# A change to a kernel

A Trainium2 kernel in raw Bass. Each change is traced through the code before it is run; then its result is given, and at the end why.

## The inputs

From the reference program:

~~~python
D_MODEL = 1024
BATCH = 1
SEQ = 1024
DEPTH = 2
DEC_BATCH = 8
DEC_SEQ = 16
PAST_LEN = 256
CHUNK = 64
META = 16
N_HEADS = 16
HEAD_DIM = 64
N_KV_A = 2
WINDOW = 128
WIN_CHUNKS = WINDOW // CHUNK
N_KV_B = 1
N_IDX_HEADS = 8
IDX_DIM = 64
TOPK_MAX = 256
Q_BLOCK = 128
D_FF = 2816
CONV_W = 3
NUM_BUCKETS = 32
MAX_DISTANCE = 128
EPS = 1e-6
N_A = (DEPTH + 1) // 2
N_B = DEPTH // 2
QKV_A = (N_HEADS + 2 * N_KV_A) * HEAD_DIM
QKV_B = (N_HEADS + 2 * N_KV_B) * HEAD_DIM
IN_B = QKV_B + N_IDX_HEADS * IDX_DIM + IDX_DIM + N_IDX_HEADS
SPLIT_B = (N_HEADS * HEAD_DIM, (N_HEADS + N_KV_B) * HEAD_DIM, QKV_B,
           QKV_B + N_IDX_HEADS * IDX_DIM, QKV_B + N_IDX_HEADS * IDX_DIM + IDX_DIM)
kernel_name = "hybrid_swa_sink_dsa_convffn_stream_step"
_drawn_inputs = setup_inputs
def setup_inputs(seed: int = 0) -> dict:
    key = jax.random.key(seed)
    ks = jax.random.split(key, 32)
    f32 = jnp.float32
    nbuf = min(WINDOW, PAST_LEN)
    def nrm(k, shape, scale=1.0):
        return jax.random.normal(k, shape, f32) * scale
    return {
        "x_prompt": nrm(ks[0], (BATCH, SEQ, D_MODEL)),
        "x_sample": nrm(ks[1], (DEC_BATCH, DEC_SEQ, D_MODEL)),
        "cache_meta_k_a": nrm(ks[2], (N_A, DEC_BATCH, META, N_KV_A, HEAD_DIM)),
        "cache_meta_v_a": nrm(ks[3], (N_A, DEC_BATCH, META, N_KV_A, HEAD_DIM)),
        "cache_win_k_a": nrm(ks[4], (N_A, DEC_BATCH, nbuf, N_KV_A, HEAD_DIM)),
        "cache_win_v_a": nrm(ks[5], (N_A, DEC_BATCH, nbuf, N_KV_A, HEAD_DIM)),
        "cache_meta_k_b": nrm(ks[6], (N_B, DEC_BATCH, META, N_KV_B, HEAD_DIM)),
        "cache_meta_v_b": nrm(ks[7], (N_B, DEC_BATCH, META, N_KV_B, HEAD_DIM)),
        "cache_k_b": nrm(ks[8], (N_B, DEC_BATCH, PAST_LEN, N_KV_B, HEAD_DIM)),
        "cache_v_b": nrm(ks[9], (N_B, DEC_BATCH, PAST_LEN, N_KV_B, HEAD_DIM)),
        "cache_kidx_b": nrm(ks[10], (N_B, DEC_BATCH, PAST_LEN, IDX_DIM)),
        "state_conv": nrm(ks[11], (DEPTH, DEC_BATCH, CONV_W - 1, D_FF)),
        "meta_tokens": nrm(ks[12], (META, D_MODEL)),
        "rpe_table": nrm(ks[13], (NUM_BUCKETS, N_HEADS), 0.5),
        "g_attn": 1.0 + nrm(ks[14], (DEPTH, D_MODEL), 0.01),
        "g_ffn": 1.0 + nrm(ks[15], (DEPTH, D_MODEL), 0.01),
        "g_final": 1.0 + nrm(ks[16], (D_MODEL,), 0.01),
        "w_qkv_a": nrm(ks[17], (N_A, D_MODEL, QKV_A), D_MODEL ** -0.5),
        "sinks_a": nrm(ks[18], (N_A, N_HEADS), 0.5),
        "w_o_a": nrm(ks[19], (N_A, N_HEADS * HEAD_DIM, D_MODEL), (N_HEADS * HEAD_DIM) ** -0.5),
        "w_in_b": nrm(ks[20], (N_B, D_MODEL, IN_B), D_MODEL ** -0.5),
        "w_o_b": nrm(ks[21], (N_B, N_HEADS * HEAD_DIM, D_MODEL), (N_HEADS * HEAD_DIM) ** -0.5),
        "w_gate": nrm(ks[22], (DEPTH, D_MODEL, D_FF), D_MODEL ** -0.5),
        "w_up": nrm(ks[23], (DEPTH, D_MODEL, D_FF), D_MODEL ** -0.5),
        "conv_w": nrm(ks[24], (DEPTH, CONV_W, D_FF), CONV_W ** -0.5),
        "conv_b": nrm(ks[25], (DEPTH, D_FF), 0.01),
        "w_down": nrm(ks[26], (DEPTH, D_FF, D_MODEL), D_FF ** -0.5),
    }
def setup_inputs(seed=0):
    import zlib
    import numpy as np
    out = dict(_drawn_inputs(seed))
    spreads = {}
    factors = {'g_attn': 2.943, 'g_ffn': 2.876, 'g_final': 5.714, 'sinks_a': 7.798, 'conv_b': 3.336}
    for name, (base, spread) in spreads.items():
        noise = np.random.default_rng([zlib.crc32(name.encode()), seed]).standard_normal(out[name].shape)
        drawn = base * np.exp(spread * noise) if base else spread * noise
        out[name] = __import__('jax').numpy.asarray(drawn.astype(out[name].dtype))
    for name, factor in factors.items():
        out[name] = (out[name] * factor).astype(out[name].dtype)
    return out
~~~

## The kernel

This version passes the check below. Parts that the changes do not touch are left out, as marked.

~~~python
from contextlib import ExitStack
import numpy as np
import concourse.bass as bass
from concourse import mybir
F32 = mybir.dt.float32
F32R = mybir.dt.float32r
I32 = mybir.dt.int32
I16 = mybir.dt.int16
U16 = mybir.dt.uint16
BF16 = mybir.dt.bfloat16
ALU = mybir.AluOpType
ACT = mybir.ActivationFunctionType
# ... lines 13 to 15 left out
META = 16
# ... lines 17 to 44 left out
BAND = 2 * P
FLEN = 384
SUB = DEC_BATCH * (2 + DEC_SEQ)
CW = META + BAND
# ... lines 49 to 79 left out
def build(nc, a, out):
    with ExitStack() as ctx:
        def sem(name):
            return ctx.enter_context(nc.semaphore(name))
# ... lines 84 to 114 left out
        small = sb("small", [P, 64])
        rs_f = sb("final_scale", [P, 9])
        kth_c = sb("kth", [P, 4, 7])
        row15 = small[:, 0:HEADS]
# ... lines 119 to 196 left out
        tb = [psum(f"ps_tr{i}", [P, 512]) for i in range(2)]
# ... lines 198 to 233 left out
        for kind, c0, n in proj_a:
# ... lines 235 to 243 left out
        for i, (kind, c0, n) in enumerate(proj_b):
# ... lines 245 to 254 left out
        def last_job(c):
            def after_norm(base, i):
                return base + i
# ... lines 258 to 268 left out
        def ffn_job(base, i):
            if i < 4:
                return base + i
            it, k = divmod(i - 4, 6)
            jb = base + 4 + 12 * it
# ... lines 274 to 328 left out
        def plan_groups(layer, j0, v0):
            at, load, j, v = [], {"dve": 0.0, "act": 0.0}, j0, v0
            for n in range(NU + LAG):
                step = []
                if n + 2 < NU and is_stream(n + 2) and UNITS[n + 2]["b"] >= 0:
                    step.append({"keys": n + 2, "w": 320 if layer == 0 else 272, "blocks": [], "last": False})
# ... lines 335 to 338 left out
                if n >= LAG:
                    for blocks in block_groups(layer, n - LAG):
                        step.append({"keys": None, "u": n - LAG, "blocks": blocks, "w": P * len(blocks), "last": "rinv" in blocks})
                for g in step:
# ... lines 343 to 350 left out
                for k, g in enumerate([g for g in step if g["keys"] is None]):
                    g["first"] = k == 0
                at.append(step)
# ... lines 354 to 358 left out
        BY_V = {g["v"]: g for at in AT for step in at for g in step if g["keys"] is None}
        UNIT_GROUPS = [[[g for step in at for g in step if g["keys"] is None and g["u"] == i] for i in range(NU)] for at in AT]
        KEY_GROUP = [{g["keys"]: g for step in at for g in step if g["keys"] is not None} for at in AT]
# ... lines 362 to 439 left out
                        for r in range(2):
                            ops.append(("far", r))
                    for r in range(2):
                        if layer and t == 7:
                            ops.append(("meta", r))
                        ops.append(("near", r))
                    free[layer].append(dict(last))
                    got = {}
                    for op in ops:
                        count += 1
                        got[op] = count
                        if not wide:
                            last[i % 2] = count
                        elif op[0] == "meta":
                            last["m"] = count
                        elif op[0] == "near":
                            last[1] = count
                        else:
                            last[0] = count
                            if far_keys(t) > 512:
                                last[1] = count
                    got["end"] = count
                    red[layer].append(got)
            return red, free
        RED, FREE = reductions()
        def score_counts():
            got, count = [[], []], 0
            for layer in range(2):
                for i in range(NU):
                    t = UNITS[i]["t"]
                    two = layer and t is not None and 3 <= t < 6
                    got[layer].append((count + 1, count + (2 if two else 1)))
                    count = got[layer][-1][1]
            return got
        SC = score_counts()
        parked = sem("residual_parked")
        ki_dup = sem("index_keys_both_halves")
        ki_in = [sem(f"index_keys_in{i}") for i in range(DEC_BATCH)]
        tos_in = sem("to_stream_in")
        wi_out = sem("index_weights_out")
        wi_in = sem("index_weights_in")
        kth_in = sem("kth_in")
        ix_raw = sem("index_products_done")
        ix_relu = sem("index_relu_done")
        ix_acc = sem("index_scores_added")
        ix_sum = sem("index_stream_summed")
        ix_sraw = sem("index_stream_products_done")
        ix_srelu = sem("index_stream_relu_done")
# ... lines 488 to 493 stand in the diff
        p_scaled = sem("projections_scaled")
        masks = sem("masks_done")
        kb_dup = sem("k_b_both_halves")
        sbb_in = sem("stream_bias_b_in")
        bb_in = sem("bias_band_b_in")
        kb_in = sem("stream_b_keys_in")
        vb_in = sem("stream_b_values_in")
        mask_in = sem("stream_b_mask_in")
        zb = sem("zeros_b")
        back = [sem(f"residual_back{i}") for i in range(KT)]
        gf_in = sem("final_gain_in")
        fin_scaled = sem("final_first_half_scaled")
        kdup = sem("k_both_halves")
        ca_in = sem("bias_band_in")
        ca_done = sem("bias_band_masked")
        sb_in = sem("stream_bias_in")
        sa_in = [sem("stream_keys_in0"), sem("stream_keys_in1")]
        sv_in = [sem("stream_values_in0"), sem("stream_values_in1")]
        pad_done = sem("attention_pad_zeroed")
        ctx_out = sem("conv_context_stores")
        p_sc = sem("pair_scores_done")
        p_red = sem("pair_reduction_done")
        p_q = sem("stream_queries_staged")
        sv_zero = sem("stream_values_zeroed")
        first_in = sem("first_tile_bias_in")
        p_exp = sem("pair_probs_done")
        p_rinv = sem("pair_row_sum_inverse_done")
        p_wide = sem("pair_inverse_repeated")
        p_tr = sem("pair_probs_transposed")
        p_ev = [sem("pair_probs_out0"), sem("pair_probs_out1")]
        p_pv = sem("pair_values_done")
        p_ohi = sem("pair_output_hi_done")
        p_out = sem("pair_output_lo_done")
        p_mul = sem("pair_output_scaled")
        p_sink = sem("pair_sinks_set")
        p_comb = sem("pair_bias_plus_mask_done")
        vbd_zero = sem("meta_values_zeroed")
        vbd_in = sem("meta_values_in")
        kbd_done = sem("meta_keys_done")
        srow = sb("sink_rows", [P, 2, 3])
        s_srow = sem("sink_rows_done")
        def kt_a(g):
            return x4["kt0"] if g == 0 else x4["kt1"]
        N_CONST = 6 + 2 + 2 + 32
        NORM_G = (0, 2, 1, 3, 4)
        gul_done = sem("hidden_lo_done")
        guh_done = sem("hidden_hi_done")
        conv_step = sem("conv_step")
# ... lines 542 to 546 left out
        def wait_at(eng, s, value, per, i):
            if i is None:
                eng.wait_ge(s, value)
            else:
                eng.wait_ge(s, value + per * i)
                eng.nop(nofuse=True)
# ... lines 553 to 573 left out
        def ffn_dve(dve, l, j0):
# ... lines 575 to 614 left out
            def up(F, u, j, i):
# ... lines 616 to 630 left out
                dve.tensor_tensor(x3["gu_lo"][:, u, :], gb[:], x3["gu_hi"][:, u, :].bitcast(F32),
                                  ALU.subtract).then_inc(gul_done, 1)
# ... lines 633 to 643 left out
            def take_ctx(gi0):
                for gi in (gi0, gi0 + 1):
# ... lines 646 to 648 left out
                    dve.tensor_copy(x3["ctx_rows"][:, 4 * gi * P:4 * gi * P + n], tb[g % 2][0:18, 0:n]).then_inc(tr_out[g % 2], 1)
# ... lines 650 to 653 left out
                residual(dve, l, jb + 2, 1, i)
                tap_next(F, 0, 1, i)
                residual(dve, l, jb + 3, 2, i)
                tap_next(F, 0, 2, i)
                for m in range(3, KT):
                    residual(dve, l, jb + 1 + m, m, i)
                ctx(0)
                up(F, 0, jb + 9, i)
                ctx(2)
                gate(F + 1, 1, jb + 10, i)
                up(F + 1, 1, jb + 11, i)
                ctx(4)
            with dve.Fori(0, FT // 2 - 2) as i:
                pair(F0 + 2, jb, i, lambda gi: None)
            pair(F0 + FT - 2, jb + 12 * (FT // 2 - 2), None, take_ctx)
        IX = [(i, t, p) for i in range(IDX_HEADS // 2) for t in range(2, QT) for p in range(2)]
        NIX = len(IX)
        IXC = []
        for i in range(IDX_HEADS // 2):
            for t in range(2, QT):
                w = P * (t + 1)
                parts = 1 if w <= 512 else 2
                for c in range(parts):
                    IXC.append({"i": i, "t": t, "c0": c * w // parts, "c1": (c + 1) * w // parts,
                                "unit": (QT - 2) * i + t - 2, "last": c == parts - 1})
        NIXC = len(IXC)
        half, half_c = NIX // 2, NIXC // 2
        def relu_done(n):
            return 2 * next(m for m, x in enumerate(IXC) if x["last"] and x["unit"] == n // 2) + n % 2 + 1
        wi_scale = HD ** -0.5 * IDX_HEADS ** -0.5
        def search_cols(c):
            if c < 6:
                o = sc_off[c + 2]
                return hreg["scm"][:, o + META:o + width_b(c + 2)]
            return hreg["sc_s"][:, 0:PAST + DEC_SEQ]
        def high_half(c):
            return search_cols(c).bitcast(I16)[:, 1::2]
        def low_half(c):
            return search_cols(c).bitcast(U16)[:, 0::2]
        def low_kept(c):
            n = search_cols(c).shape[1]
            if c < 4:
                o = sum(P * (i + 3) for i in range(c))
                return hreg["low_keep"][:].rearrange("p a n -> p (a n)").bitcast(U16)[:, o:o + n]
            if c < 6:
                o = 1024 * (5 - c)
                return x4["ki_old"][:].rearrange("p b a n -> p (b a n)").bitcast(U16)[:, o:o + n]
            return x4["ki_spare"][:].bitcast(U16)[:, 0:n]
# ... lines 702 to 714 stand in the diff
            return (x4["ki_old"] if b < 4 else x3["ki_new"])[:, b % 4, :, :]
        J_MIX = J_PB + 3
        MIX = half_c // 2
        assert J_MIX % 2 == 1
        MIXED = 3 * MIX
        def ix_bank(m, p):
            if m >= MIXED:
                return far[p][:, 512 * (m % 2):512 * (m % 2) + 512]
            return tb[p][:] if m % 2 == 0 else ps[m >= MIX][:, p, :]
        def stream_bank(b):
            return po if b % 2 == 0 else tb[0]
        def stream_behind(m):
            b = m - MIXED - 2
            return b if 0 <= b < DEC_BATCH else None
        def mask_b(t):
            if t < 2:
                return hreg["m01"][:, 144 * t:144 * t + width_b(t)]
            return hreg["scm"][:, sc_off[t]:sc_off[t] + width_b(t)]
        block = ctx.enter_context(nc.Block())
        @block.sync
        def _(sp):
            def load_w(c):
                if c >= 2:
                    sp.wait_ge(w_split, c - 1)
                src = chunk_src[c]
                n = src.shape[2]
                sp.dma_start(raw[c % 2][:, :, 0:n], src).then_inc(w_raw[c % 2], 16)
            def down_rows(l, f):
                return a["w_down"][l][bass.ds(f * P, P), :].rearrange("p (m n) -> p m n", m=KT)
            def load_ffn(l, c0):
                gate, up = a["w_gate"][l], a["w_up"][l]
                def one(c, src, lo):
                    sp.wait_ge(w_split, lo)
                    sp.dma_start(raw[c % 2][:], src).then_inc(w_raw[c % 2], 16)
                for c, w, f in ((0, gate, 0), (1, up, 0), (2, gate, 1), (3, up, 1)):
                    one(c0 + c, w_cols(w, f * P, P), c0 + c - 1)
                with sp.Fori(0, FT // 2 - 1) as i:
                    f = 2 * i + 2
                    srcs = [gate[:, bass.ds(f * P, P)], None, None, up[:, bass.ds(f * P, P)],
                            gate[:, bass.ds(f * P + P, P)], up[:, bass.ds(f * P + P, P)]]
                    for k, src in enumerate(srcs):
                        if k in (1, 2):
                            src = down_rows(l, 2 * i + k - 1)
                        else:
                            src = src.rearrange("(k p) n -> p k n", p=P)
                        one(c0 + 4 + k, src, c0 + 4 + k - 1 + 6 * i)
                for k in range(2):
                    one(c0 + 64 + k, a["w_down"][l][(FT - 2 + k) * P:(FT - 1 + k) * P, :]
# ... lines 763 to 931 left out
            def load_stream(b):
# ... lines 933 to 939 left out
                else:
                    sp.wait_ge(srch, STREAM_MASKS)
# ... lines 942 to 962 left out
            sp.wait_ge(srch, SRCH_OPS + len(MASK_STEPS))
# ... lines 964 to 983 left out
        def _(pool):
            def split(c, n=P, waits=None):
# ... lines 986 to 990 left out
                pool.tensor_tensor(wlo[c % 3][:, :, 0:n], raw[c % 2][:, :, 0:n],
                                   whi[c % 3][:, :, 0:n].bitcast(F32), ALU.subtract).then_inc(w_split, 1)
# ... lines 993 to 1000 left out
            def split_ffn(c0, m):
# ... lines 1002 to 1005 left out
                with pool.Fori(0, FT // 2 - 1) as i:
                    for k in range(6):
# ... lines 1008 to 1017 left out
                        pool.tensor_tensor(wlo[c % 3][:], raw[c % 2][:], whi[c % 3][:].bitcast(F32),
                                           ALU.subtract).then_inc(w_split, 1)
                for c in range(c0 + 64, c0 + 66):
                    split(c)
            def split_output(layer, i):
# ... lines 1023 to 1033 left out
                pool.tensor_tensor(dst(XL), o, dst(OH).bitcast(F32), ALU.subtract).then_inc(p_out, 1)
# ... lines 1035 to 1041 left out
            def set_sinks(i):
# ... lines 1043 to 1046 left out
                if u["b"] is None:
                    c0, step = (0, 545) if u["t"] else (128, 289)
                    src = sinkn[:, 2 * u["pr"]:2 * u["pr"] + 2]
                else:
                    c0, step = 0, 2 * unit_width(0, i) + 1
                    src = srow[:, :, 2]
                pool.tensor_copy(x12["xa"][:, i % 3, c0:c0 + step + 1:step], src).then_inc(p_sink, 1)
# ... lines 1054 to 1064 left out
            def add_masks(i):
# ... lines 1066 to 1075 left out
                if t >= 2:
                    pool.wait_ge(srch, tile_masks(t))
                if t == 0:
                    pool.tensor_copy(comb[:, BAND:BAND + 2 * META].rearrange("p (a n) -> p a n", a=2), two[:, :, P - META:P])
                    dst = comb[:, P:P + 320].rearrange("p (a n) -> p a n", a=2)[:, :, 0:P]
                    bias, mask = two[:, :, P:BAND], mask_b(0)[:, META:META + P]
                else:
                    dst = bass.AP(tensor=comb.tensor, offset=comb.offset, ap=[list(comb.ap[0]), [BAND + 2 * META, 2], [1, BAND]])
                    bias, mask = two, mask_b(t)[:, META + far_keys(t):META + far_keys(t) + BAND]
                pool.tensor_tensor(dst, bias, mask.unsqueeze(1).to_broadcast([P, 2, mask.shape[1]]), ALU.add).then_inc(p_comb, 1)
# ... lines 1086 to 1121 left out
            for i, (kind, c0, n) in enumerate(proj_b):
# ... lines 1123 to 1163 left out
        def _(pe):
# ... lines 1165 to 1197 left out
            def square_sum(m, g):
# ... lines 1199 to 1201 left out
                for i in range(NCH):
                    if i == 2:
                        pe.wait_ge(ss_out, 3 * m + 1)
                    pe.matmul(tb[i % 2][:, 0:CH], mean_w[:], x4["acc"][:, i * CH:(i + 1) * CH],
# ... lines 1206 to 1280 left out
            def ctx_transposes(l, g0, gi0):
                pe.wait_ge(conv_step, 3 * FT * l + 3 * min(4 * gi0 + 8, FT))
                for gi in (gi0, gi0 + 1):
                    tr_free(g0 + gi)
                    for f in range(4 * gi, min(4 * gi + 4, FT)):
                        mm = pe.transpose(tb[(g0 + gi) % 2][0:18, (f - 4 * gi) * P:(f - 4 * gi + 1) * P], cs[:, f, :], ident[:])
# ... lines 1287 to 1291 left out
            def prompt(layer, lead, scores, keys, values, meta_values):
                def transposes(g):
# ... lines 1294 to 1299 left out
                    for k, b in enumerate(g["blocks"]):
                        if b == "rinv" and i >= WIDE:
                            pe.wait_ge(p_wide, wide(layer, i))
                            mm = pe.transpose(tb[j % 2][:, P * k:P * (k + 1)],
                                              inverse(layer, i).rearrange("p r d -> p (r d)"), ident[:])
                        elif b == "rinv":
                            pe.wait_ge(p_rinv, NU * layer + i + 1)
                            for r in range(2):
                                mm = pe.matmul(tb[j % 2][HD * r:HD * (r + 1), P * k:P * (k + 1)],
                                               stat(2, i, r).to_broadcast([P, HD]), ident[:], start=True, stop=True)
                        else:
                            c = meta_col(layer, i) if b == "meta" else xcol(layer, i, *b)
                            mm = pe.transpose(tb[j % 2][:, P * k:P * (k + 1)], x[:, c:c + P], ident[:])
# ... lines 1313 to 1375 left out
            for k in range(KT):
                mm = pe.transpose(tb[0][:, k * 5:(k + 1) * 5], x3["grow"][:, k * P:(k + 1) * P], ident[0:5, 0:5])
            mm.then_inc(pe_tr, 1)
            for g in range(1, G_X):
                tt, kk = divmod(g - 1, 2)
                if kk == 0:
                    pe.wait_ge(x_in[tt], 16)
                tr_free(g)
                for i in range(4):
                    k = 4 * kk + i
                    if tt < 9:
                        mm = pe.transpose(tb[g % 2][:, i * P:(i + 1) * P], x12["x_in"][:, tt, k * P:(k + 1) * P], ident[:])
                    else:
                        mm = pe.transpose(tb[g % 2][:, i * META:(i + 1) * META], x12["m_in"][:, k * P:(k + 1) * P], ident[0:META, 0:META])
                mm.then_inc(pe_tr, 1)
            def constants():
                pe.wait_ge(const_in, 16 * N_CONST)
                for l in range(2):
                    g = G_X + l
                    tr_free(g)
                    for f in range(FT):
                        mm = pe.transpose(tb[g % 2][:, f * 20:(f + 1) * 20], x3["crow"][:, l, f * P:(f + 1) * P], ident[0:20, 0:20])
# ... lines 1398 to 1400 left out
                pe.matmul(tb[g % 2][0:HEADS, 0:FLEN], x3["tab"][:], x3["bsel"][:], start=True, stop=True).then_inc(pe_tr, 1)
# ... lines 1402 to 1405 left out
            for i, (kind, _, n) in enumerate(proj_a):
# ... lines 1407 to 1413 left out
            for gi in range(2):
                g = G_KV_A + gi
                tr_free(g)
                for i in range(4):
                    mm = pe.transpose(tb[g % 2][:, i * P:(i + 1) * P], x4["vf"][:, cols(4 * gi + i)], ident[:])
# ... lines 1419 to 1421 left out
            pe.transpose(tb[g % 2][:, 0:P], x4["vf"][:, 0:P], ident[:])
            pe.transpose(tb[g % 2][:, P:2 * P], x4["vf"][:, MAIN:MAIN + SAMPLE], ident[:]).then_inc(pe_tr, 1)
            g = G_KV_A + 3
            tr_free(g)
            for i, c in enumerate((cols(QT - 1), slice(MAIN, MAIN + SAMPLE), slice(0, P))):
                for kv in range(KV_A):
                    mm = pe.transpose(tb[g % 2][:, i * P + kv * HD:i * P + (kv + 1) * HD], kt_a(kv)[64:128, c], ident[64:128, 64:128])
            mm.then_inc(pe_tr, 1)
            def keys_a(g):
# ... lines 1431 to 1434 left out
                for kv in range(KV_A):
                    d = slice(HD * kv, HD * (kv + 1))
                    for src, rows, c in ((x12["sa_k"], P, 0), (x12["sa_kc"], 32, P)):
                        for p in range(2):
                            mm = pe.matmul(tb[j % 2][HD * p:HD * (p + 1), 160 * kv + c:160 * kv + c + rows],
# ... lines 1440 to 1491 left out
            for par in range(2):
                g = G_KI + par
                tr_free(g)
                for i, tt in enumerate((range(0, 5), range(5, 9))[par]):
                    c = cols(tt) if tt < 8 else slice(MAIN, MAIN + SAMPLE)
                    mm = pe.transpose(tb[g % 2][:, 72 * i:72 * (i + 1)], x4["kit"][0:72, c], ident[0:72, 0:72])
                mm.then_inc(pe_tr, 1)
            def cached(b):
# ... lines 1500 to 1502 left out
                for i in range(2):
                    mm = pe.transpose(tb[g % 2][:, P * i:P * (i + 1)], ki_cached(b)[:, i, :], ident[:])
# ... lines 1505 to 1564 left out
            for gi in range(3):
# ... lines 1566 to 1571 left out
                for i in range(4 if gi < 2 else 2):
                    tt = 4 * gi + i
                    c = cols(tt) if tt < 8 else slice(MAIN, MAIN + SAMPLE) if tt == 8 else slice(0, P)
                    mm = pe.transpose(tb[1][:, P * i:P * (i + 1)], x4["kt2"][:, c], ident[:])
# ... lines 1576 to 1578 left out
            def keys_b(g):
# ... lines 1580 to 1582 left out
                for src, rows, c in ((hreg["sb_k"][:, 0, :], P, 0), (hreg["sb_k"][:, 1, :], P, P), (hreg["sb_kc"][:], META, PAST)):
                    for p in range(2):
                        mm = pe.matmul(tb[j % 2][HD * p:HD * (p + 1), c:c + rows], src, ident[0:rows, 0:rows], start=True, stop=True)
# ... lines 1586 to 1650 left out
            def lead_b():
                pe.wait_ge(w_split, C_WOB + 1)
                pe.wait_ge(cand_new, CAND["low"] + S2 - 2)
# ... lines 1654 to 1664 left out
            def turn_final(gi):
                g = G_FIN + gi
                kk, tt = divmod(gi, 9)
                c = cols(tt) if tt < 8 else slice(MAIN, MAIN + SAMPLE)
                tr_free(g)
                for i in range(4):
                    mm = pe.transpose(tb[g % 2][:, P * i:P * (i + 1)], h[:, 4 * kk + i, c], ident[:])
# ... lines 1672 to 1683 left out
        def take_rows(eng, copy, g):
            eng.wait_ge(pe_tr, g + 1)
            bank = tb[g % 2]
            if g == 0:
                src, dst = bank[:, 0:40].rearrange("p (k n) -> p k n", k=KT), gT[:]
            elif g < G_X:
                tt, kk = divmod(g - 1, 2)
                if tt < 9:
                    c = cols(tt) if tt < 8 else slice(MAIN, MAIN + SAMPLE)
                    src, dst = bank[:, :].rearrange("p (k n) -> p k n", k=4), h[:, 4 * kk:4 * kk + 4, c]
                else:
                    src = bank[:, 0:4 * META].rearrange("p (k n) -> p k n", k=4)
                    dst = h[:, 4 * kk:4 * kk + 4, 0:META]
# ... lines 1697 to 1701 left out
        def take_pair_probs(eng, copy, layer, g):
            j, bank, w = g["j"], tb[g["j"] % 2], g["w"]
# ... lines 1704 to 1718 left out
        def take_kv_a(eng, copy, g):
            eng.wait_ge(pe_tr, g + 1)
            i = g - G_KV_A
            bank = tb[g % 2]
# ... lines 1723 to 1732 left out
        def _(act):
            def copy(dst, src, scale=1.0):
                return act.activation(dst, src, ACT.Copy, scale=scale)
            def norm(m, j_prev):
# ... lines 1737 to 1753 left out
                for i in range(NCH if m < 4 else 0):
                    act.wait_ge(ss_done, 3 * m + i + 1)
                    act.activation(R[:, i * CH:(i + 1) * CH], tb[i % 2][:, 0:CH], ACT.Sqrt, bias=eps[:, 0:1]).then_inc(ss_out, 1)
            def prompt(layer):
# ... lines 1758 to 1761 left out
                def probs(i, r):
# ... lines 1763 to 1767 left out
                    act.activation(x, x, ACT.Exp, bias=stat(0, i, r), scale=-1.0, accum_out=stat(1, i, r)).then_inc(p_exp, 1)
# ... lines 1769 to 1800 left out
            act.wait_ge(parked, 16)
            def take_cached(b):
                g = G_KIS + b
                act.wait_ge(pe_tr, g + 1)
                copy(x3["kit_s"][:, b, :], tb[g % 2][:, 0:PAST]).then_inc(tr_out[g % 2], 1)
            def relu_chunk(m, p):
                x = IXC[m]
                act.wait_ge(ix_raw, m + 1)
                if x["c0"] == 0 and x["unit"] >= 2:
                    act.wait_ge(ix_acc, 2 * x["unit"] - 3 + p)
                act.activation(rl(2 * x["unit"] + p)[:, x["c0"]:x["c1"]], ix_bank(m, p)[:, 0:x["c1"] - x["c0"]],
                               ACT.Relu).then_inc(ix_relu, 1)
            def relu_stream(b):
                act.wait_ge(ix_sraw, b + 1)
                if b >= 4:
                    act.wait_ge(ix_sum, b - 3)
                act.activation(x3["rl_s"][:, b % 4, :], stream_bank(b)[:, 0:272], ACT.Relu).then_inc(ix_srelu, 1)
            for b in range(DEC_BATCH):
                take_cached(b)
            for m in range(NIXC):
                for p in range(2):
                    relu_chunk(m, p)
                if stream_behind(m) is not None:
                    relu_stream(stream_behind(m))
            def counts(view, cand_at, n_before):
                act.wait_ge(cand_new, cand_at)
                for k, c in enumerate(ACT_COLS):
                    x = view(c)
                    if k == 2:
                        act.wait_ge(act_cnt, 3 * n_before + 1)
                    out_ = x4["rl1"][:].bitcast(BF16)[:, 1024 * (k % 2):1024 * (k % 2) + x.shape[1]]
                    act.activation(out_, x, ACT.Sign, bias=candm[:, c:c + 1], scale=-1.0,
                                   accum_out=cnt[:, c:c + 1]).then_inc(act_cnt, 1)
            def take_projection(i):
                j = J_PB + i
                act.wait_ge(mm_done, j + 1)
                if i == 5:
                    copy(c3(x4["kt2"][:]), pse(j)).then_inc(evac[j % 2], 1)
                else:
                    copy(c3(q[:, i - 6, :]), pse(j), -HD ** -0.5).then_inc(evac[j % 2], 1)
            def take_kv_b(g):
                act.wait_ge(pe_tr, g + 1)
                k = 4 * (g - G_KV_B)
                m = min(4, 10 - k)
                copy(hreg["kvtok"][:, k:k + m, :], tb[1][:, 0:P * m].rearrange("p (k n) -> p k n", k=m)).then_inc(tr_out[g % 2], 1)
            act.wait_ge(ix_sum, DEC_BATCH)
            steps = ([("sign", 0, high_half)] + [("high", j, high_half) for j in range(S1)]
                     + [("above", 0, high_half)] + [("low", j, low_kept) for j in range(S2)])
            after = {4: 5, 7: 6, 10: 7, 13: 8, 17: 9, 20: 10, 23: 11, 27: 12, 30: 13}
# ... lines 1850 to 1855 stand in the diff
                    take_kv_b(kv_after[n])
            prompt(1)
            norm(3, J_FFB)
            ffn_act(act, copy, 1, J_FFB)
            norm(4, J_FIN)
            act.wait_ge(mm_done, J_FIN + 1)
            act.activation(rs_f[:], far[0][:, 0:9], ACT.Sqrt, bias=eps[:, 0:1]).then_inc(rs_out, 1)
            act.wait_ge(r_done, 13)
            for tt in range(9):
                g = G_FIN + tt
                act.wait_ge(tr_out[g % 2], g // 2 + 1)
                y = x12["yt"][:, tt, 0:512]
                copy(y, y, rs_f[:, tt:tt + 1]).then_inc(fin_scaled, 1)
        @block.vector
        def _(dve):
            def copy(dst, src):
                return dve.tensor_copy(dst, src)
            def low_part(m, k):
                dve.wait_ge(xh_done, 8 * m + k + 1)
                g = gT[:, k, NORM_G[m]:NORM_G[m] + 1]
                dve.scalar_tensor_tensor(XL[:, k, :], h[:, k, :], g, XH[:, k, :].bitcast(F32),
                                         ALU.mult, ALU.subtract).then_inc(xl_done, 1)
            def add_square(m, k):
                if k and (k % 2 == 0 or m == 0 or (m in (1, 3) and k == KT - 1)):
                    dve.wait_ge(sq_done, 8 * m + k + 1)
                    if k > 1:
                        dve.wait_ge(acc_done, 7 * m + k - 1)
                    dve.tensor_tensor(x4["acc"][:], x4["acc"][:], x4["sq1" if k % 2 == 0 else "sq0"][:], ALU.add).then_inc(acc_done, 1)
            def scale(m):
                for i in range(NCH):
                    dve.wait_ge(ss_out, 3 * m + i + 1)
                    r = R[:, i * CH:(i + 1) * CH]
                    dve.reciprocal(r, r).then_inc(r_done, 1)
                dve.wait_ge(r_done, 3 * (m + 1))
            def add_and_norm(m, j0):
                for k in range(KT + 1):
                    if k < KT:
                        if m == 3:
                            dve.wait_ge(back[k], 16)
                        residual(dve, (m - 1) // 2, j0 + k, k)
                    if k:
                        if m == 2:
                            low_part(m, k - 1)
                        if k < KT - 1 or m not in (1, 3):
                            add_square(m, k - 1)
                    if m in (1, 3) and k == KT - 2:
                        for i in range(KT - 1):
                            dve.wait_ge(xl_read, KT * (m // 2) + i + 1)
                            low_part(m, i)
# ... lines 1905 to 1963 left out
            dve.tensor_tensor(sinkn[:], row15, sinkn[:], ALU.subtract).then_inc(s_srow, 1)
            dve.tensor_tensor(srow[:, :, 2], srow[:, :, 1], srow[:, :, 0], ALU.subtract).then_inc(s_srow, 1)
            for i, (kind, c0, _) in enumerate(proj_a):
# ... lines 1967 to 1969 left out
                if kind == "k":
                    dve.tensor_tensor(c3(x4["kt0"][0:64, :]), src[0:64], c3(R[0:64, :]), ALU.mult)
                    ins = dve.tensor_tensor(c3(x4["kt1"][64:128, :]), src[64:128], c3(R[64:128, :]), ALU.mult)
                elif kind == "v":
# ... lines 1974 to 2002 left out
            def reduce_a(i, r):
# ... lines 2004 to 2008 left out
                if u["b"] is not None:
                    bias = x4["sbias_a"][:, r, :] if u["b"] >= 0 else x4["sbias_a"][:, r, 128:144]
                    sink = srow[:, r, 2:3]
                else:
                    bias = ca[:, u["pr"], CW * r:CW * (r + 1)] if u["t"] else first[:, u["pr"], 144 * r:144 * (r + 1)]
                    sink = sinkn[:, 2 * u["pr"] + r:2 * u["pr"] + r + 1]
                dve.tensor_tensor_reduce(x_of(0, i)[:, a:b], far[r][:, o:o + w], bias, 1.0, sink, ALU.add, ALU.min,
# ... lines 2016 to 2019 left out
            add_and_norm(2, J_PB - KT)
            dve.wait_ge(sq_done, 24)
            dve.wait_ge(mm_done, J_PB + 1)
            dve.tensor_tensor(c3(x4["kit"][0:72, :]), pse(J_PB)[0:72], c3(R[0:72, :]), ALU.mult).then_inc(evac[J_PB % 2], 1)
            dve.wait_ge(parked, 16)
            dve.wait_ge(ctx_out, 32)
            def take_qi(i):
                j = J_PB + 1 + i
                dve.wait_ge(mm_done, j + 1)
                dst, src = hreg[f"qi{i % 2}"], ps[j % 2]
                if i >= 2:
                    dve.wait_ge(ix_raw, MIX * (i - 1))
                o = MAIN - 2 * CH
                dve.tensor_tensor(x3["qis"][:, :, i, :], src[:, 2, o:o + SAMPLE].rearrange("p (b t) -> p b t", b=DEC_BATCH),
                                  R[:, MAIN:MAIN + SAMPLE].rearrange("p (b t) -> p b t", b=DEC_BATCH), ALU.mult)
                dve.tensor_tensor(c3(dst[:]), pse(j), c3(R[:]), ALU.mult).then_inc(evac[j % 2], 1)
            take_qi(0)
            kitok = hreg["kitok"]
            for par in range(2):
                g = G_KI + par
                dve.wait_ge(pe_tr, g + 1)
                n = (5, 4)[par]
                src = tb[g % 2][:, 0:72 * n].rearrange("p (k c) -> p k c", k=n)
                dve.tensor_copy(kitok[:, 5 * par:5 * par + n, 0:HD], src[:, :, 0:HD])
                dve.tensor_scalar(kitok[:, 5 * par:5 * par + n, HD:], src[:, :, HD:], wi_scale, None, ALU.mult).then_inc(tr_out[g % 2], 1)
            take_qi(1)
            def add_scores(n):
                i, t, p = IX[n]
                hd = 2 * i + p
                dst = search_cols(t - 2)
                dve.wait_ge(ix_relu, relu_done(n))
                w = kitok[:, t, HD + hd:HD + hd + 1]
                src = rl(n)[:, 0:P * (t + 1)]
                if hd == 0:
                    dve.tensor_scalar(dst, src, w, None, ALU.mult).then_inc(ix_acc, 1)
                else:
                    dve.wait_ge(ix_acc, n if p else n - 2 * (QT - 2) + 2)
                    dve.scalar_tensor_tensor(dst, src, w, dst, ALU.mult, ALU.add).then_inc(ix_acc, 1)
            for g in (G_KI, G_KI + 1):
                dve.wait_ge(tr_out[g % 2], g // 2 + 1)
            for i, (n0, n1) in enumerate(((0, half // 2), (half // 2, 3 * half // 2))):
                for n in range(n0, n1 - 3):
                    add_scores(n)
                take_qi(2 + i)
                for n in range(n1 - 3, n1):
                    add_scores(n)
            for n in range(3 * half // 2, NIX):
                add_scores(n)
            dve.wait_ge(ix_sum, DEC_BATCH)
            dve.tensor_copy(hreg["sc_s"][:, 0:272], near[:, 0:272]).then_inc(sc_done, 1)
# ... lines 2070 to 2076 stand in the diff
                ins.then_inc(srch, 1)
                step[0] += 1
                dve.wait_ge(srch, step[0])
            inadm = [search_cols(c)[0:64, P * (c + 2) + 64:P * (c + 3)] for c in range(6)]
            bufs = (x4["rl1"], x4["ki_old"][:].rearrange("p a b n -> p (a b n)"))
            unread = (hreg["ptb_h"][:].bitcast(BF16), cs[:].rearrange("p f n -> p (f n)").bitcast(BF16))
            dve.wait_ge(sc_done, 1)
            dve.wait_ge(ix_acc, NIX)
            dve.wait_ge(kth_in, 16)
            def counts(view, n_before, i=None, per=0):
                for k, c in enumerate(DVE_COLS):
                    x = view(c)
                    if n_before or k >= 2:
                        wait_at(dve, cnt_done, 4 * n_before + k - 1, 4 * per, i)
                    dve.tensor_scalar(unread[k % 2][:, 0:x.shape[1]], x, candm[:, c:c + 1], None, ALU.is_lt, ALU.add,
                                      accum_out=cnt[:, c:c + 1]).then_inc(cnt_done, 1)
                wait_at(dve, act_cnt, 3 * n_before + 3, 3 * per, i)
                wait_at(dve, cnt_done, 4 * n_before + 4, 4 * per, i)
            for c in range(6):
                ins = dve.memset(inadm[c], -BIG)
            done(ins)
            dve.memset(candm, -0.5).then_inc(cand_new, 1)
            dve.wait_ge(cand_new, 1)
            done(dve.tensor_tensor(tmp, M_, K_, ALU.mult))
            done(dve.tensor_tensor(kk, W_, tmp, ALU.subtract))
            done(dve.tensor_tensor(need, K_, N1, ALU.subtract))
            counts(high_half, COUNTS["sign"])
            done(dve.tensor_tensor(pred, cnt, kk, ALU.is_le))
            done(dve.tensor_scalar(sign, pred, 2.0, -1.0, ALU.mult, ALU.add))
            done(dve.tensor_tensor(need, need, pred, ALU.mult))
            done(dve.tensor_tensor(need, need, N1, ALU.add))
            done(dve.tensor_tensor(need, need, M_, ALU.mult))
            done(dve.tensor_tensor(kk, W_, need, ALU.subtract))
            def flip(fill):
                for c in range(7):
                    x = search_cols(c)
                    ins = dve.tensor_scalar(x, x, sign[:, c:c + 1], None, ALU.mult)
                done(ins)
                for c in range(6):
# ... lines 2116 to 2122 stand in the diff
                base = step[0]
# ... lines 2124 to 2141 stand in the diff
                ins = dve.scalar_tensor_tensor(low_kept(c), high_half(c), high[:, c:c + 1], low_half(c), ALU.is_equal, ALU.mult)
            done(ins)
            dve.tensor_scalar(candm, candm, 0.5, None, ALU.add).then_inc(cand_new, 1)
            dve.wait_ge(cand_new, CAND["above"])
# ... lines 2146 to 2152 stand in the diff
            done(dve.tensor_tensor(thr, bits_made, sign, ALU.mult))
            n0 = 4 * (COUNTS["low"] + S2)
            eq = raw[0][:].rearrange("p k n -> p (k n)").bitcast(BF16)
            nth = raw[1][:].rearrange("p k n -> p (k n)").bitcast(U16)
            assert step[0] == SRCH_OPS, step[0]
            def mask_step(c, k, made):
                x = search_cols(c)
                n = x.shape[1]
                A, B = eq[:, 0:n], nth[:, 0:n]
                t1, n1 = thr[:, c:c + 1], need[:, c:c + 1]
                dve.wait_ge(srch, made)
                if k == 0:
                    dve.tensor_scalar(x, x, sign[:, c:c + 1], None, ALU.mult).then_inc(srch, 1)
                elif k == 1:
                    dve.memset(inadm[c], -BIG).then_inc(srch, 1)
                elif k == 2:
                    dve.tensor_scalar(B, x, t1, None, ALU.is_gt, ALU.add, accum_out=cnt[:, c:c + 1]).then_inc(srch, 1)
                elif k == 3:
                    dve.tensor_scalar(A, x, t1, None, ALU.is_equal)
                    dve.tensor_tensor(n1, K_[:, c:c + 1], cnt[:, c:c + 1], ALU.subtract).then_inc(srch, 1)
                elif k == 4:
                    dve.tensor_tensor_scan(B, A, A, 0.0, ALU.add, ALU.bypass).then_inc(srch, 1)
                elif k == 5:
                    dve.scalar_tensor_tensor(A, B, n1, A, ALU.is_le, ALU.mult).then_inc(srch, 1)
                elif k == 6:
                    dve.scalar_tensor_tensor(A, x, t1, A, ALU.is_gt, ALU.add).then_inc(srch, 1)
                elif k == 7:
                    dve.tensor_scalar(x, A, -BIG, BIG, ALU.mult, ALU.add).then_inc(srch, 1)
            dve.wait_ge(w_split, C_WOB + 3)
            def reduce_far_b(i, r):
                t = UNITS[i]["t"]
                F = far_keys(t)
                if not F:
                    return
                if r == 0:
                    dve.wait_ge(p_sc, SC[1][i][0])
                    dve.wait_ge(srch, tile_masks(t))
                x0 = 0 if r == 0 else width_b(t) + CW
                f0 = 512 * (i % 2) if t < 3 else 0
                dve.tensor_tensor_reduce(x_of(1, i)[:, x0:x0 + F], far[r][:, f0:f0 + F], mask_b(t)[:, META:META + F],
                                         1.0, BIG, ALU.add, ALU.min, stat(3, i, r)).then_inc(p_red, 1)
            def reduce_near_b(i, r):
                t, w = UNITS[i]["t"], unit_width(1, i)
                x, o = x_of(1, i), near_at(i)
                if r == 0:
                    dve.wait_ge(p_sc, SC[1][i][1])
                    dve.wait_ge(p_comb, i + 1)
                if t is None:
                    bias = rreg["comb_s"][:, r, 0:w] if w > META else rreg["comb_s"][:, r, 256:272]
                    dve.tensor_tensor_reduce(x[:, w * r:w * (r + 1)], far[r][:, o:o + w], bias, 1.0, BIG, ALU.add, ALU.min,
# ... lines 2203 to 2220 left out
            def mask_between(n):
                if n == 2:
                    dve.memset(OH[:, :, T - 2:T].bitcast(F32), 0.0).then_inc(pad_done, 1)
                if n < len(MASK_STEPS):
                    mask_step(*MASK_STEPS[n], SRCH_OPS + n)
# ... lines 2226 to 2230 left out
            for gi in range(18):
                g = G_FIN + gi
                kk, tt = divmod(gi, 9)
# ... lines 2234 to 2238 left out
                y, gain = x12["yt"][:, tt, 512 * kk:512 * (kk + 1)], x12["gfin"][:, 512 * kk:512 * (kk + 1)]
                if kk == 0:
                    dve.tensor_tensor(y, tb[g % 2][:], gain, ALU.mult).then_inc(tr_out[g % 2], 1)
                else:
                    dve.scalar_tensor_tensor(y, tb[g % 2][:], rs_f[:, tt:tt + 1], gain, ALU.mult, ALU.mult).then_inc(tr_out[g % 2], 1)
# ... lines 2244 to 2252 left out
def kernel(**inputs):
# ... lines 2254 to 2259 left out
    for name, x in given.items():
        x = np.ascontiguousarray(x)
        arrays["in_" + name] = x
        a[name] = nc.dram_tensor("in_" + name, x.shape, mybir.dt.from_np(x.dtype), kind="ExternalInput").ap()
    out = [nc.dram_tensor(f"out_{i}", shape, F32, kind="ExternalOutput").ap() for i, shape in enumerate(OUT_SHAPES)]
# ... lines 2265 to 2267 left out
~~~

## The check

Each version is built for the chip and then run in the instruction-level simulator with its race detector on. The run must end, and the outputs must be finite and agree with the reference within bounds. A version can fail by a data race, a semaphore race, a deadlock, NaN or inf, wrong values, a read of memory that it has not written, or a refusal by the build. The simulator fills memory that was never written with NaN and refuses most reads of bytes that still belong to an earlier tile. The race detector takes semaphore waits and drains, with what follows from them, as order. Queue order serves between TensorE's matmuls and transposes, except in the row-tile case below; on another engine it does not order a compute instruction's write after an earlier compute instruction's read, whatever the distance. It also counts as data races, when nothing orders them, two engines on one PSUM bank and 32-partition quadrant, reads included; two matmuls from different row tiles of one tiling mode into one bank and quadrant; and two Pool instructions in which different Q7 cores both read or both write the same 16 partitions, the cores being counted from each operand's start partition. A wait on an engine's compute instruction covers its earlier compute instructions. Most reads of SBUF or PSUM bytes last written under another tensor's name are refused, padding included.

## Change 1, to the kernel above

~~~diff
--- before.py
+++ after.py
@@ -488,6 +488,7 @@
         tos_scaled = sem("to_stream_scaled")
         sc_done = sem("stream_scores_out")
         srch = sem("search_step")
+        above_done = sem("candidate_less_next_bit_done")
         cnt_done = sem("counts_done")
         cand_new = sem("candidate_ready")
         act_cnt = sem("act_counts_done")
@@ -702,13 +703,16 @@
         S1, S2 = 15, 16
         CAND = {"sign": 1, "high": 2, "above": 3 + S1, "low": 4 + S1}
         COUNTS = {"sign": 0, "high": 1, "above": 1 + S1, "low": 2 + S1}
-        SRCH_OPS = 1 + 3 + 6 + 2 + (1 + 3 * 11) + 1 + 1 + 2 + (1 + 4 * 9) + 2 + 1
+        ABOVE = {"high": 0, "low": S1}
+        TOP = {"high": S1 - 1, "low": S2 - 1}
+        SRCH_OPS = 1 + 3 + 6 + 2 + (1 + 3 * 6) + 1 + 1 + 2 + (1 + 4 * 5) + 2 + 1
         MASK_STEPS = [(6, k) for k in (0, 2, 3, 4, 5, 6, 7)] + [(c, k) for c in range(6) for k in range(8)]
         def tile_masks(t):
             return SRCH_OPS + 1 + max(n for n, (c, _) in enumerate(MASK_STEPS) if c == t - 2)
         STREAM_MASKS = SRCH_OPS + 7
         cnt = small[:, 7:14]
         candm = small[:, 28:35]
+        above = small[:, 14:21]
         def rl(n):
             return (hreg["rl0"], x4["rl1"], x3["rl2"], x3["rl3"])[n % 4]
         def ki_cached(b):
@@ -1850,6 +1854,8 @@
             kv_after = {11: G_KV_B, 12: G_KV_B + 1, 15: G_KV_B + 2}
             for n, (kind, j, view) in enumerate(steps):
                 counts(view, CAND[kind] + j, COUNTS[kind] + j)
+                if kind in ABOVE:
+                    act.activation(above, candm, ACT.Copy, bias=-2.0 ** (TOP[kind] - j - 1)).then_inc(above_done, 1)
                 if n in after:
                     take_projection(after[n])
                 if n in kv_after:
@@ -2070,7 +2076,7 @@
             def F(o, n=7):
                 return small[:, o:o + n]
             sign, pred, tmp, need, bv = F(0), F(35), F(43), F(50), F(57, 6)
-            kk, above, bits_made = tb[0][:, 0:7], tb[0][:, 8:15], F(21)
+            kk, bits_made = tb[0][:, 0:7], F(21)
             K_, N1, W_, M_ = (kth_c[:, i, :] for i in range(4))
             step = [0]
             def done(ins):
@@ -2116,7 +2122,7 @@
                     ins = dve.memset(inadm[c], fill)
                 done(ins)
             def bits(view, kind, top, rounds, unroll):
-                for k in range(unroll + 1):
+                for k in range(unroll):
                     ins = dve.memset(bv[:, k:k + 1], 2.0 ** (top - k))
                 done(ins)
                 dve.memset(candm, 2.0 ** top - 0.5).then_inc(cand_new, 1)
@@ -2124,18 +2130,18 @@
                 with dve.Fori(0, rounds) as i:
                     for j in range(unroll):
                         wait_at(dve, cand_new, CAND[kind] + j, unroll, i)
-                        dve.tensor_scalar(above, candm, bv[:, j + 1:j + 2], None, ALU.subtract).then_inc(srch, 1)
                         counts(view, COUNTS[kind] + j, i, unroll)
                         dve.tensor_tensor(pred, cnt, kk, ALU.is_le).then_inc(srch, 1)
-                        wait_at(dve, srch, base + 2 * j + 2, 2 * unroll + 1, i)
+                        wait_at(dve, above_done, ABOVE[kind] + j + 1, unroll, i)
+                        wait_at(dve, srch, base + j + 1, unroll + 1, i)
                         dve.scalar_tensor_tensor(candm, pred, bv[:, j:j + 1], above, ALU.mult, ALU.add).then_inc(cand_new, 1)
                     wait_at(dve, cand_new, CAND[kind] + unroll, unroll, i)
                     dve.scalar_tensor_tensor(bv, bv, 2.0 ** -unroll, bv, ALU.mult, ALU.bypass).then_inc(srch, 1)
-                    wait_at(dve, srch, base + 2 * unroll + 1, 2 * unroll + 1, i)
-                step[0] += rounds * (2 * unroll + 1)
+                    wait_at(dve, srch, base + unroll + 1, unroll + 1, i)
+                step[0] += rounds * (unroll + 1)
                 dve.wait_ge(cand_new, CAND[kind] + rounds * unroll)
             flip(-1.0)
-            bits(high_half, "high", 14, 3, 5)
+            bits(high_half, "high", TOP["high"], 3, 5)
             high = F(0 + 43)
             done(dve.tensor_copy(high, candm))
             for c in range(7):
@@ -2146,7 +2152,7 @@
             counts(high_half, COUNTS["above"])
             done(dve.tensor_tensor(kk, kk, W_, ALU.add))
             done(dve.tensor_tensor(kk, kk, cnt, ALU.subtract))
-            bits(low_kept, "low", 15, 4, 4)
+            bits(low_kept, "low", TOP["low"], 4, 4)
             done(dve.tensor_copy(bits_made.bitcast(I16)[:, 1::2], high))
             done(dve.tensor_copy(bits_made.bitcast(U16)[:, 0::2], candm))
             thr = pred
~~~

### Trace

1. The hunks in order.
 - Hunk 1 adds the semaphore `above_done`.
 - Hunk 2 adds tables `ABOVE` and `TOP`, changes `SRCH_OPS`, and names `above = small[:, 14:21]` (SBUF).
 - Hunk 3 has ACT write `above` from `candm` after each counting step of kinds "high" and "low".
 - Hunk 4 drops the old `above = tb[0][:, 8:15]` (PSUM); `kk` stays at `tb[0][:, 0:7]` and `bv = F(57, 6)` stays.
 - Hunk 5 shortens the memset loop over `bv` from `unroll + 1` to `unroll` columns.
 - Hunk 6 removes the DVE subtraction, adds a wait on `above_done`, and renumbers the `srch` waits and the step total.
 - Hunks 6 and 7 pass `TOP["high"]` and `TOP["low"]` as the start exponents.

2. Column map of `small`, 64 columns wide: sign 0:7, `cnt` 7:14, `above` 14:21, `bits_made` 21:28, `candm` 28:35, `pred` 35:42, `tmp`/`high` 43:50, `need` 50:57, `bv` 57:63. Does the new `above` collide? `row15 = small[:, 0:HEADS]` covers 0:16 and so shares columns 14 and 15. Its printed reader is DVE's `dve.tensor_tensor(sinkn[:], row15, ...)`, long before the search on the same engine. ACT's first write of `above` follows a wait on `cand_new`, which DVE increments after several waits of its own, including `done` steps. A wait on a later DVE instruction covers the earlier ones. No live search vector occupies 14:21, and the tensor name is the same. Closed.

3. Values of `above`. The old code had `candm - bv[:, j + 1]`, where in round i, `bv[:, j+1]` is 2^(top - unroll*i - j - 1). With absolute step n = unroll*i + j, that is 2^(top-n-1). The new ACT line adds `-2.0 ** (TOP[kind] - j - 1)`; Python binds `**` before the unary minus, so the bias is negative. Its `j` runs over `range(S1)` or `range(S2)`, thus is absolute.
 - high: TOP 14; n=0 gives -8192, n=7 gives -64, n=14 gives -0.5.
 - low: TOP 15; n=0 gives -16384, n=15 gives -0.5.
 The old last trips gave the same: high i=2, j=4 had 2^(14-10-5) = 0.5. The Trainium skill's ScalarE page gives func(scale*in + bias) in fp32 with immediate operands; the values are multiples of one half below 2^17, so exact. Legal SBUF-to-SBUF operands, 7 columns each. Closed.

4. `above_done` counts. ACT order is sign, 15 high, above, 16 low; only high and low are in `ABOVE`. High step n brings it to n+1. DVE waits `ABOVE["high"] + j + 1` plus 5*i: 1 at first, 8 at i=1, j=2, and 15 at i=2, j=4. Low starts from 15: first wait 16, middle (i=2, j=1) 15+2+8 = 25, last 15+4+12 = 31 = 15+16. All are met, and one engine increments.
 Could ACT and DVE wait on each other? ACT's `above` needs `cand_new` for that step only, waited on in `counts(view, CAND[kind] + j, ...)`, and its own earlier instructions. DVE raised that value before. ACT's `take_projection` comes after the addition within a step. No new cycle.

5. Ordering of `candm` and `above` between engines.
 - RAW on `candm`: ACT has waited on `cand_new` at CAND+n before the read.
 - WAR on `candm`: the DVE overwrite follows the `above_done` wait, which covers ACT's read and its earlier Sign reads.
 - RAW on `above`: the same wait.
 - WAR on `above`: step n+1's ACT write follows `cand_new` from step n's DVE reader.
 - Phase boundary: `candm` is reset for "low" after DVE waited for `act_cnt` 51 in `counts(high_half, COUNTS["above"])`, which covers ACT's Sign reads of the "above" step. Closed.

6. `srch` counts. Per round there are now `unroll` increments from `pred` and one from the `bv` scaling. The waits are `base + j + 1` with stride `unroll + 1`: high round 0 waits 1..5 then 6, round 1 waits 7..11 then 12, round 2 ends at 18. `step[0]` gains 18 = 3*6 for high and 20 = 4*5 for low. `SRCH_OPS` has `(1 + 3 * 6)` and `(1 + 4 * 5)`, where the 1 is the memset `done`. The assert agrees, and the mask waits are expressed through `SRCH_OPS`. Closed.
 WAR on `pred`: step n+1 writes it after `wait_at(dve, cand_new, ...)` for the previous reader. Closed.

7. `tb[0]` keeps only `kk`, which DVE alone touches in the printed search lines; the printed `take_kv_b` uses `tb[1]`. Removing `above` from that bank adds no access.

8. `bv` columns. The loop `for k in range(unroll)` writes columns 0..4 of `bv` in the "high" call (`small` 57..61). Column 5, `small` 62, was formerly written by k = 5 as 2^9. Is it still read? The subtraction reading `bv[:, j + 1:j + 2]` is gone, and the combining line reads `bv[:, j:j + 1]` with j at most 4. But the line
 `dve.scalar_tensor_tensor(bv, bv, 2.0 ** -unroll, bv, ALU.mult, ALU.bypass)`
 takes the whole view, and `bv` is still `F(57, 6)`: columns 57..62. So at the end of the first high round all six columns are read, column 62 among them, before any printed write to it.

9. Could another line have written column 62? Printed views of `small` are `row15` (0:16), `cnt`, `candm`, `above`, and the F views listed in step 2; `bits_made` ends at 28 and `need` at 57. None but `bv` itself reaches 62. The "low" call, unroll 4, writes columns 0..3 and comes later. A memset of all of `small` could stand in left-out lines; none is printed, so the read rests on unwritten bytes. Its product lands back in column 62 and enters no candidate, so finite outputs would otherwise result; yet the read itself happens on every schedule, with NaN as content.

10. Weighing. Values, semaphore counts, the assert, and the ACT/DVE ordering all close. The one fault is the six-column scaling of `bv` after only five columns are memset. It is met at the end of the first round of the "high" search and is deterministic, unless an unseen line initialises `small`. The forecast is a refused read of never-written memory.

Verdict before the run: it reads memory that it has not written, or goes out of bounds (chance of passing: 24 in 100).

### Result

The version read memory that it had not written, or went out of bounds.

~~~text
RuntimeError: Attempt to read data for sbuf tensor small (id: 21) accessed memory that's partially uninitialized
~~~

## Trying a fix

Step 8 of the trace found this fault. The message's tensor `small` is read by the scaling line over `bv = F(57, 6)`, columns 57 to 62. With `range(unroll)`, column 62 has no printed write. The repair narrows the view to five columns, the most that either search uses.

~~~diff
--- before.py
+++ after.py
@@ -2076,5 +2076,5 @@
             def F(o, n=7):
                 return small[:, o:o + n]
-            sign, pred, tmp, need, bv = F(0), F(35), F(43), F(50), F(57, 6)
+            sign, pred, tmp, need, bv = F(0), F(35), F(43), F(50), F(57, 5)
             kk, bits_made = tb[0][:, 0:7], F(21)
             K_, N1, W_, M_ = (kth_c[:, i, :] for i in range(4))
~~~

The high search sets columns 57 to 61 before scaling exactly those five. The low search resets four; its scaling also reads column 61, which holds a finite value left by the high search and is no longer used. No instruction, wait or count changes. The remaining risk is a second fault hidden behind the early stop, such as another user of columns 14 to 20 in left-out lines or the new cross-engine handoff. Chance of passing: 90 in 100.

The patched version passed the check.

The run confirms that the narrower view cures the fault; the patched version was not run on a chip. It removes the read itself, adds no order, and gives up nothing of the change. Slicing both operands and the output of the scaling line to `bv[:, 0:unroll]` would serve too, untested here; it would also leave out the unused fifth column in "low".

## Why change 1 failed

The rule is the check's own: a DVE instruction may not read memory that no instruction has written, even where the product enters no result. Before the change the memset loop ran to `unroll + 1`, because the subtraction used `bv[:, j + 1:j + 2]`, and so in the "high" call, which comes first, it filled the whole view.

By the code a chip's results would be unharmed (not run): the stray product goes back to its own column, and the candidate uses only `bv[:, j:j + 1]` with `j` up to 4. Only the checker objects.

The trace in hindsight. Step 8 decided it, by setting the memset columns against the width of the view. Recounted, these hold: the `above_done` waits 1, 8, 15, 16, 25 and 31; the `srch` rounds ending at 6, 12 and 18; 20 increments for "low"; biases from -8192 to -0.5 and from -16384 to -0.5. Step 9 left open that a left-out line might set all of `small`. The message settles that some bytes read were unwritten, and the patched version, which differs only in the width, ties this to column 62. Its pass also settles for this check the doubts of steps 2 to 7 about ordering, values and the new ACT instruction.

To carry over. When a change drops the last use of a buffer's extra column and shortens the loop that fills it, check every instruction that takes the whole view, and compare its width with the columns still written.
